# A change to a kernel

A Trainium2 kernel in Tile for eight cores. Each change is traced through the code before it is run; then its result is given, and at the end why.

## The inputs

From the reference program:

~~~python
D_MODEL = 1024
BATCH = 1
SEQ = 512
DEPTH = 1
HEAD_DIM = 64
POOL_WINDOWS = (2, 4, 8, 16)
POOL_WIDTH = D_MODEL // 4
POOL_GROUP = POOL_WIDTH // len(POOL_WINDOWS)
RWKV_WIDTH = 3 * D_MODEL // 8
RWKV_HEADS = RWKV_WIDTH // HEAD_DIM
DECAY_LORA = 64
ICLR_LORA = 64
GATE_LORA = 128
VRES_LORA = 32
RWKV_GN_EPS = 64e-5
RWKV_COLS = 3 * RWKV_WIDTH + DECAY_LORA + ICLR_LORA + GATE_LORA
MLSTM_WIDTH = D_MODEL - POOL_WIDTH - RWKV_WIDTH
MLSTM_HEADS = MLSTM_WIDTH // HEAD_DIM
MLSTM_CONV = 4
MLSTM_CHUNK = 64
MLSTM_COLS = 4 * MLSTM_WIDTH + 2 * MLSTM_HEADS
D_MIX = POOL_WIDTH + RWKV_WIDTH + MLSTM_WIDTH
D_IN = POOL_WIDTH + RWKV_COLS + MLSTM_COLS
N_EXPERTS = 32
TOP_K = 4
D_FF = D_MODEL
SWIGLU_LIMIT = 7.0
SWIGLU_ALPHA = 1.702
MOE_BLOCK = 256
LN_EPS = 1e-5
DEEPNORM_ALPHA = (2 * DEPTH) ** 0.25
DEEPNORM_BETA = (8 * DEPTH) ** -0.25
kernel_name = 'hybrid_pool_rwkv7_mlstm_moe_deepnorm'
F32 = jnp.float32
~~~

The reference program's inputs, by name, type and shape, before any split over the cores:

~~~text
x: bfloat16 [1, 512, 1024]
w_in: bfloat16 [1, 1024, 3212]
pool_w: bfloat16 [1, 4, 64, 64]
pool_scale: bfloat16 [1, 256]
rwkv_mu: bfloat16 [1, 1408]
rwkv_w0: bfloat16 [1, 384]
rwkv_w2: bfloat16 [1, 64, 384]
rwkv_a0: bfloat16 [1, 384]
rwkv_a2: bfloat16 [1, 64, 384]
rwkv_g2: bfloat16 [1, 128, 384]
rwkv_kk_scale: bfloat16 [1, 384]
rwkv_ka: bfloat16 [1, 384]
rwkv_rk: bfloat16 [1, 6, 64]
rwkv_lnx_g: bfloat16 [1, 384]
rwkv_lnx_b: bfloat16 [1, 384]
rwkv_v0: bfloat16 [0, 384]
rwkv_v1: bfloat16 [0, 1024, 32]
rwkv_v2: bfloat16 [0, 32, 384]
mlstm_conv_w: bfloat16 [1, 4, 768]
mlstm_conv_b: bfloat16 [1, 768]
mlstm_b_i: bfloat16 [1, 6]
mlstm_b_f: bfloat16 [1, 6]
mlstm_norm_g: bfloat16 [1, 384]
w_out: bfloat16 [1, 1024, 1024]
ln1_g: bfloat16 [1, 1024]
ln1_b: bfloat16 [1, 1024]
router_w: bfloat16 [1, 1024, 32]
router_b: bfloat16 [1, 32]
w_gate_up: bfloat16 [1, 32, 1024, 2048]
b_gate_up: bfloat16 [1, 32, 2048]
w_down: bfloat16 [1, 32, 1024, 1024]
b_down: bfloat16 [1, 32, 1024]
ln2_g: bfloat16 [1, 1024]
ln2_b: bfloat16 [1, 1024]
~~~

## The kernel

This version passes the check below. Parts that the changes do not touch are left out, as marked.

~~~python
import ml_dtypes
import numpy as np
import concourse.bass as bass
import concourse.tile as tile
from concourse import mybir
A = mybir.AluOpType
AF = mybir.ActivationFunctionType
F32 = mybir.dt.float32
BF = mybir.dt.bfloat16
ALPHA = 2.0 ** 0.25
CAP = 128
GROUPS = [list(range(8))]
def input_shard_spec():
    ax = ("core_a", "core_b", "hbm")
    return {
        "w_gate_up": (None, ax, None, None),
        "w_down": (None, ax, None, None),
        "b_gate_up": (None, ax, None),
    }
def _consts():
    p = np.arange(128)
    q, r = p // 64, p % 64
    same = (q[:, None] == q[None, :])
# ... lines 24 to 34 left out
    cols["iota"] = np.tile(np.arange(CAP)[None, :], (128, 1))
    cols["caus"] = le
    cols["rst"] = np.tile((np.arange(256) % 64 != 0)[None, :], (128, 1))
# ... lines 38 to 42 left out
    f["avg"] = 0.5 * (r[:, None] == r[None, :])
    def pack(d, dt):
        off, o = {}, 0
        for k, v in d.items():
            off[k] = (o, v.shape[1])
            o += v.shape[1]
        return off, np.concatenate([np.asarray(v, np.float32) for v in d.values()], 1).astype(dt)
# ... lines 50 to 59 left out
def kernel(tc, ins, outs, dbg=None):
    nc = tc.nc
    mm = nc.tensor.matmul
    act = nc.scalar.activation
    dve, pool_e, sc = nc.vector, nc.gpsimd, nc.scalar
# ... lines 65 to 70 left out
    def dump(name, ap):
        if dbg is not None and dbg.get("name") == name:
            nc.gpsimd.dma_start(out=dbg["out"](ap), in_=ap)
    ctxs = []
    def openp(name, space="sb", bufs=1, **kw):
        g = (tc.sbuf_pool if space == "sb" else tc.psum_pool)(name=name, bufs=bufs, **kw)
        ctxs.append(g)
        return g, g.__enter__()
    _perg, per = openp("per")
    _wpg, wp = openp("wts")
    dnp = None
    _psg, psp = openp("ps", "ps", bufs=8)
    def ps(name, dt=F32):
        return psp.tile([128, 512 if dt == F32 else 1024], dt, name=name, tag="ps")
    def bcast(ap, shape):
        return ap.to_broadcast(shape)
    cb = per.tile([128, ba.shape[1]], BF, name="cb")
    cf = per.tile([128, fa.shape[1]], F32, name="cf")
    def C(k):
        o, n = bo[k]
        return cb[:, o:o + n]
    def CF(k):
        o, n = fo[k]
        return cf[:, o:o + n]
    yall = per.tile([128, 8, 64], BF, name="yall")
    allh = per.tile([128, 4, 2, 512], BF, name="allh")
    gm = per.tile([128, 4, 4], F32, name="gm")
    hf = per.tile([128, 512], F32, name="hf")
    hb = per.tile([128, 512], BF, name="hb")
    lnp = per.tile([128, 4, 512], BF, name="lnp")
    rw = per.tile([128, 8, 32], F32, name="rw")
    rb = per.tile([128, 32], BF, name="rb")
    bgu_r = per.tile([64, 128], BF, name="bgu_r")
    bgu = per.tile([128, 64], F32, name="bgu")
    bgu1 = per.tile([128, 64], F32, name="bgu1")
    bdn = per.tile([32, 1024], BF, name="bdn")
    gT = per.tile([32, 64], BF, name="gT")
    prjA = wp.tile([128, 8192], BF, name="wgu", tag="wgu", bufs=6)
    prjB = wp.tile([128, 8192], BF, name="wgu", tag="wgu", bufs=6)
# ... lines 110 to 114 left out
    wo = wp.tile([128, 8, 1024], BF, name="wdn", tag="wdn", bufs=1)
    mixg, mx = openp("mix")
    tpg, tp = openp("tmp", bufs=2)
    pw = mx.tile([64, 138], BF, name="pw")
    cw = mx.tile([128, 5], BF, name="cw")
    mugd = mx.tile([128, 1], BF, name="mugd")
    bif = mx.tile([128, 2], BF, name="bif")
    rows = mx.tile([128, 3, 64], BF, name="rows")
    w2bd = mx.tile([128, 2, 128], BF, name="w2bd")
    g2 = mx.tile([128, 64], BF, name="g2")
    pwt = mx.tile([128, 2, 64], BF, name="pwt")
    psc = mx.tile([128, 2], BF, name="psc")
    rct = mx.tile([128, 2, 64], F32, name="rct")
    xr = mx.tile([128, 512], BF, name="xr")
    rwb = mx.tile([128, 8, 32], BF, name="rwb")
    w_in = ins["w_in"]
    ld = nc.sync.dma_start
# ... lines 132 to 136 left out
        ld(out=x_sb[:, b, :], in_=ins["x"][0, b * 128:(b + 1) * 128, :])
    la(out=cb[:], in_=cb_d[:, :])
    def wsl(o, n, dyn):
        src = w_in[0, :, bass.ds(h * dyn + o, n)] if dyn else w_in[0, :, o:o + n]
        return src.rearrange("(k p) n -> p k n", p=128)
    ld(out=Wh[:, :, 192:448], in_=wsl(R0 + 1152, 256, 0))
    for c0, o in ((64, R0 + 384), (0, R0), (128, R0 + 768)):
        ld(out=Wh[:, :, c0:c0 + 64], in_=wsl(o, 64, 64))
    for i in (2, 3, 0, 1):
        ld(out=Wh[:, :, 448 + 64 * i:512 + 64 * i], in_=wsl(Q0 + 384 * i, 64, 64))
    with nc.allow_non_contiguous_dma(reason="gate columns"):
        ld(out=Wg, in_=wsl(Q0 + 1536, 12, 0))
    ld(out=Wp[:], in_=wsl(0, 256, 0))
    def hsl(name):
        return ins[name][0, bass.ds(h * 64, 64)].unsqueeze(1)
    with nc.allow_non_contiguous_dma(reason="small params"):
# ... lines 153 to 163 left out
        for j, n in enumerate(("mlstm_b_i", "mlstm_b_f")):
            lg_(out=bif[:, j:j + 1], in_=ins[n][0, bass.ds(h, 1)].partition_broadcast(128))
        for j in range(2):
            lg_(out=cw[64 * j:64 * j + 64, 0:4], in_=ins["mlstm_conv_w"][0, :, bass.ds(h * 64 + 384 * j, 64)].rearrange("t c -> c t"))
            lg_(out=cw[64 * j:64 * j + 64, 4:5], in_=ins["mlstm_conv_b"][0, bass.ds(h * 64 + 384 * j, 64)].unsqueeze(1))
    def late_loads():
        ld(out=cf[:], in_=cf_d[:, :])
        for g in range(2):
            ld(out=pwt[64 * g:64 * g + 64, :, :], in_=ins["pool_w"][0, g:4:2, :, :].rearrange("j c d -> c j d"))
        ld(out=rct[:], in_=rc_d[bass.ds(pid, 1), :, :].rearrange("a p (j t) -> p (a j) t", j=2))
        with nc.allow_non_contiguous_dma(reason="small params"):
            ld(out=psc[:], in_=ins["pool_scale"][0, :].rearrange("(j c) -> c j", j=2))
        ld(out=g2[:], in_=ins["rwkv_g2"][0, :, bass.ds(h * 64, 64)])
        for j, n in enumerate(("rwkv_lnx_g", "rwkv_lnx_b", "mlstm_norm_g")):
            ld(out=rows[:, j, :], in_=ins[n][0, bass.ds(h * 64, 64)].partition_broadcast(128))
    def later_loads():
        ld(out=rwb[:], in_=ins["router_w"][0, :, :].rearrange("(k p) e -> p k e", p=128))
        for dh in range(2):
            ld(out=xr[64 * dh:64 * dh + 64, :], in_=ins["x"][0, bass.ds(pid * 64, 64), 512 * dh:512 * dh + 512])
        for j, n in enumerate(("ln1_g", "ln1_b", "ln2_g", "ln2_b")):
            for dh in range(2):
                ld(out=lnp[64 * dh:64 * dh + 64, j, :], in_=ins[n][0, 512 * dh:512 * dh + 512].partition_broadcast(64))
        ld(out=rb[:], in_=ins["router_b"][0, :].partition_broadcast(128))
        ld(out=bgu_r[:], in_=ins["b_gate_up"][0, :, :].rearrange("e (b f) -> (e b) f", f=128))
        ld(out=bdn[:], in_=ins["b_down"][0, :, :])
    wgu, wdn, wld = [None] * 4, [None] * 4, []
    def wdma(out, in_):
        i = nc.sync.dma_start(out=out, in_=in_)
        if len(wld) >= 6:
            tc.add_manual_dep(i.ins, wld[-6].ins.name, mybir.DependencyInfo(mybir.DependencyClass.Sync, mybir.DependencyReason.DATA), reason="throttle")
        wld.append(i)
    def load_gu(e):
        wgu[e] = []
        src = ins["w_gate_up"][0, e, :, :].rearrange("(k p) (t q n) -> p k t q n", p=128, t=2, q=2)
        for q in range(2):
            t = wp.tile([128, 8192], BF, name="wgu", tag="wgu", bufs=6)
            w = t[:].rearrange("p (k t n) -> p k t n", k=8, t=2)
            wgu[e].append(w)
            for k in range(0, 8, 2):
                for t_ in range(2):
                    wdma(w[:, k:k + 2, t_, :], src[:, k:k + 2, t_, q, :])
    def load_dn(e):
        t = wp.tile([128, 8, 1024], BF, name="wdn", tag="wdn", bufs=1) if e % 2 == 0 else wp2.tile([128, 8, 1024], BF, name="wdn", tag="wdn2")
        wdn[e] = t[:]
        src = ins["w_down"][0, e, :, :].rearrange("(k p) n -> p k n", p=128)
        for k in range(0, 8, 2):
            wdma(wdn[e][:, k:k + 2, :], src[:, k:k + 2, :])
    late_loads()
    load_gu(0)
    later_loads()
    wdma(wo[:, 0:2, :], ins["w_out"][0, 0:256, :].rearrange("(j p) n -> p j n", p=128))
    for g in range(2):
        for j in range(2):
            wdma(wo[64 * g:64 * g + 64, 2 + 3 * j:5 + 3 * j, :], ins["w_out"][0, 256 + 384 * g + 192 * j:448 + 384 * g + 192 * j, :].rearrange("(j p) n -> p j n", p=64))
    load_gu(1)
    man = tc.manual_schedule(engines={mybir.EngineType.Activation})
    f2 = lambda a: a.rearrange("p a b -> p (a b)")
    ident = C("ident")
    ALL = slice(0, 128)
    Hs = [slice(0, 64), slice(64, 128)]
    def t32(name, tag=None, dt=F32):
        return mx.tile([128, 4, 64], dt, name=name, tag=tag or name)
    def bdt(name, shape):
        t = mx.tile(shape, BF, name=name)
        dve.memset(t[:], 0.0)
        return t
# ... lines 230 to 233 left out
    eps = mx.tile([128, 4], F32, name="eps")
    for j, v in enumerate((64e-5, 1e-5, 1.0, float(15 * np.log(2.0)))):
        dve.memset(eps[:, j:j + 1], v)
    epl = per.tile([128, 1], F32, name="epl")
    dve.memset(epl[:], 1e-5)
    Va = mx.tile([128, 4, 65], BF, name="Va")
    dve.memset(Va[:, :, 64:65], 1.0)
    man.__enter__()
    nc.scalar.preload_act_table_set("exp_and_others")
    n_ev = 0
    for b in range(4):
        for kh in range(2):
            pt = ps("xt", BF)
            for k4 in range(4):
                k = kh * 4 + k4
                nc.tensor.transpose(pt[:, k4 * 128:(k4 + 1) * 128], x_sb[:, b, k * 128:(k + 1) * 128], ident)
            dst = xT[:, kh * 4:kh * 4 + 4, 16 + 128 * b:144 + 128 * b]
            src = pt[:, 0:512].rearrange("p (k t) -> p k t", k=4)
            if n_ev % 2:
                sc.copy(dst, src)
            else:
                dve.tensor_copy(dst, src)
            n_ev += 1
    pp = ps("par")
    mm(pp[:, 0:138], lhsT=C("dup")[0:64, :], rhs=pw[:], start=True, stop=True)
    par = mx.tile([128, 10], F32, name="par")
    dve.tensor_copy(par[:], pp[:, 0:10])
    for g in range(2):
        sc.copy(w2bd[Hs[g], :, Hs[g]], pp[Hs[g], 10:138].rearrange("p (j n) -> p j n", j=2))
    par2 = mx.tile([128, 10], F32, name="par2")
    dve.tensor_scalar(par2[:], par[:], -1.0, 1.0, op0=A.mult, op1=A.add)
    hpar = mx.tile([128, 10], F32, name="hpar")
    dve.tensor_scalar(hpar[:], par[:], 0.5, None, op0=A.mult)
    kab = mx.tile([128, 1], F32, name="kab")
    dve.tensor_scalar(kab[:], par[:, 8:9], -0.5, 1.0, op0=A.mult, op1=A.add)
    def win(k, s, n, w, stride=128):
        a = xT[:, k, s:s + w]
        return bass.AP(a.tensor, a.offset, [list(a.ap[0]), [stride, n], [1, w]])
    def proj_par(c0, name):
        pt = ps(name)
        v = pt[:, 0:260].rearrange("p (n w) -> p n w", n=4)
        for k in range(8):
            for q in range(2):
                mm(v[64 * q:64 * q + 64], lhsT=Wh[:, k, c0:c0 + 64], rhs=win(k, 15 + 64 * q, 4, 65), start=k == 0, stop=k == 7)
        return v
    def mix(v, i, out_list):
        t = tp.tile([128, 4, 64], F32, name="mixt", tag="mixt")
        act(t[:], v[:, :, 0:64], AF.Copy, scale=par[:, i:i + 1])
        for (o, s) in out_list:
            dve.scalar_tensor_tensor(o, v[s, :, 1:65], par2[s, i:i + 1], t[s], op0=A.mult, op1=A.add)
    wdp = proj_par(192, "wd")
    adp = proj_par(256, "ad")
    wdm = t32("wdm", dt=BF)
    mix(wdp, 3, [(wdm[:], ALL)])
    adm = t32("adm", dt=BF)
    mix(adp, 4, [(adm[:], ALL)])
    thb = t32("thb", dt=BF)
    act(thb[:], wdm[:], AF.Tanh)
    kp = proj_par(64, "k")
# ... lines 293 to 295 left out
    tw, ta = t32("tw"), t32("ta")
    act(f2(tw[:]), zp[:, 0:256], AF.Tanh, scale=0.5, bias=hpar[:, 5:6])
    act(f2(ta[:]), zp[:, 256:512], AF.Tanh, scale=0.5, bias=hpar[:, 6:7])
    km = t32("km")
    mix(kp, 1, [(km[:], ALL)])
    lw = t32("lw")
    cdec = -0.5 * float(np.exp(-0.5))
    dve.tensor_scalar(lw[:], tw[:], cdec, cdec, op0=A.mult, op1=A.add)
    G = t32("G")
    dve.tensor_tensor_scan(f2(G[:]), C("rst"), f2(lw[:]), 0.0, op0=A.mult, op1=A.add)
    Gm1 = t32("Gm1", "tw")
    pool_e.tensor_tensor(Gm1[:], G[:], lw[:], op=A.subtract)
    sqk = t32("sqk", dt=BF)
    act(sqk[:], km[:], AF.Square, scale=par[:, 7:8])
    rp = proj_par(0, "r")
    vp = proj_par(128, "v")
    sp_ = ps("ssum")
    mm(sp_[:, 0:256], lhsT=C("obd"), rhs=f2(sqk[:]), start=True, stop=True)
    kq = t32("kq")
    pool_e.tensor_scalar(kq[:], ta[:], hpar[:, 8:9], kab[:], op0=A.mult, op1=A.add)
    ssm = t32("ssm", "lw")
    rm = t32("rm")
    eP, eN, ePm = t32("eP"), t32("eN"), t32("ePm")
    mix(rp, 0, [(rm[:], ALL)])
    mix(vp, 2, [(Vbd[s, :, s], s) for s in Hs])
    dve.tensor_scalar(f2(ssm[:]), sp_[:, 0:256], 1e-24, None, op0=A.max)
    cwf = mx.tile([128, 5], F32, name="cwf")
    dve.tensor_copy(cwf[:], cw[:])
    gdp = mx.tile([128, 2], F32, name="gdp")
    dve.tensor_copy(gdp[:, 0:1], mugd[:])
    dve.tensor_scalar(gdp[:, 1:2], mugd[:], -1.0, 1.0, op0=A.mult, op1=A.add)
    sgd = mx.tile([128, 512], BF, name="sgd")
    def gate_proj(hf_):
        gp = ps("gd")
        for k in range(8):
            mm(gp[:, 0:257], lhsT=Wh[:, k, 320:448], rhs=xT[:, k, 15 + 256 * hf_:272 + 256 * hf_], start=k == 0, stop=k == 7)
        return gp
    def gate_gen(hf_):
        gp = gps[hf_]
        gt = tp.tile([128, 256], F32, name="gt", tag="mixt")
        act(gt[:], gp[:, 0:256], AF.Copy, scale=gdp[:, 0:1])
        dve.scalar_tensor_tensor(gt[:], gp[:, 1:257], gdp[:, 1:2], gt[:], op0=A.mult, op1=A.add)
        yield
        act(gt[:], gt[:], AF.Tanh, scale=0.5)
        pool_e.tensor_scalar(sgd[:, 256 * hf_:256 * hf_ + 256], gt[:], 0.5, 0.5, op0=A.mult, op1=A.add)
        yield
    QTm = mx.tile([64, 512], BF, name="QTm")
    KTm = mx.tile([64, 512], BF, name="KTm")
    def conv_proj(hf_):
        qp = ps("qk")
        for k in range(8):
            mm(qp[:, 0:259], lhsT=Wh[:, k, 448:576], rhs=xT[:, k, 13 + 256 * hf_:272 + 256 * hf_], start=k == 0, stop=k == 7)
        return qp
    def conv_gen(hf_):
        qp = qps[hf_]
        u = tp.tile([128, 256], F32, name="cu", tag="cu")
        act(u[:], qp[:, 0:256], AF.Identity, scale=cwf[:, 0:1], bias=cwf[:, 4:5])
        for i in range(1, 4):
            dve.scalar_tensor_tensor(u[:], qp[:, i:i + 256], cwf[:, i:i + 1], u[:], op0=A.mult, op1=A.add)
# ... lines 355 to 357 left out
        eu = tp.tile([128, 256], F32, name="eu", tag="cu")
        act(eu[:], u[:], AF.Tanh, scale=0.5)
        for d, s in ((QTm, Hs[0]), (KTm, Hs[1])):
            dve.scalar_tensor_tensor(d[:, 256 * hf_:256 * hf_ + 256], eu[s], 1.0, u[s], op0=A.add, op1=A.mult)
        yield
    for g in range(2):
        pool_e.tensor_copy(Wh[:, :, 704 + g:705 + g], Wg[:, :, bass.ds(h + 6 * g, 1)])
    so = t32("so")
    gif = mx.tile([128, 2, 4], F32, name="gif")
    biff = mx.tile([128, 2], F32, name="biff")
    pool_e.tensor_copy(biff[:], bif[:])
    v3s = []
    for j in range(2):
# ... lines 371 to 380 left out
    act(ePm[:], Gm1[:], AF.Exp)
    act(eN[:], G[:], AF.Exp, scale=-1.0)
    act(ssm[:], ssm[:], AF.Ln, scale=float(2.0 ** 30))
    act(ssm[:], ssm[:], AF.Exp, scale=-0.5, bias=eps[:, 3:4])
    act(eP[:], G[:], AF.Exp)
    kkn = t32("kkn")
# ... lines 387 to 389 left out
    for s in Hs:
        dve.scalar_tensor_tensor(ARbd[s, :, 0, s], kkn[s], -1.0, ePm[s], op0=A.mult, op1=A.mult)
        dve.scalar_tensor_tensor(Bbd[s, :, s], bb[s], 0.5, eN[s], op0=A.mult, op1=A.mult)
    pool_e.tensor_tensor(kq[:], km[:], kq[:], op=A.mult)
    for s in Hs:
        dve.tensor_tensor(ARbd[s, :, 1, s], rm[s], eP[s], op=A.mult)
        pool_e.tensor_tensor(Kbd[s, :, s], kq[s], eN[s], op=A.mult)
    ab = mx.tile([128, 4], F32, name="ab")
    for j in range(2):
        for g in range(2):
            dve.tensor_scalar(gif[:, g, 2 * j:2 * j + 2], v3s[j][:, :, 128 + g], biff[:, g:g + 1], None, op0=A.add)
    dve.scalar_tensor_tensor(ab[:], gif[:, 1, :], -1.0, gif[:, 1, :], op0=A.mult, op1=A.max)
    act(ab[:], ab[:], AF.Exp, scale=-1.0)
    act(ab[:], ab[:], AF.Ln, bias=eps[:, 2:3])
    nc.scalar.preload_act_table_set("exp_and_others")
    for j in range(2):
        act(so[:, 2 * j:2 * j + 2, :], v3s[j][:, :, 64:128], AF.Tanh, scale=0.5)
        sc.copy(Va[:, 2 * j:2 * j + 2, 0:64], v3s[j][:, :, 0:64])
    rmk = t32("rmk", "tw")
    pool_e.tensor_scalar(rmk[:], rm[:], par[:, 9:10], None, op0=A.mult)
    for s in Hs:
        pool_e.tensor_tensor(RKbd[s, :, s], rmk[s], kq[s], op=A.mult)
    for b_ in range(4):
        pool_e.tensor_scalar(so[:, b_, :], so[:, b_, :], 0.5, 0.5, op0=A.mult, op1=A.add)
    pool_e.tensor_tensor(so[:], so[:], rows[:, 2:3, :].to_broadcast([128, 4, 64]), op=A.mult)
    dump("G", G[:])
    Yc = mx.tile([128, 4, 128], BF, name="Yc")
    nst = mx.tile([128, 2, 4, 6], F32, name="nst")
    nmv = mx.tile([128, 2, 4, 2], F32, name="nmv")
    nrs = mx.tile([128, 2, 4], F32, name="nrs")
    def stats(y, p, j):
        dve.bn_stats(nst[:, j, p, :], y)
        dve.bn_aggr(nmv[:, j, p, :], nst[:, j, p, :])
    def rstd(j, p0, p1):
        act(nrs[:, j, p0:p1], nmv[:, j, p0:p1, 1], AF.Ln, bias=eps[:, j:j + 1])
        act(nrs[:, j, p0:p1], nrs[:, j, p0:p1], AF.Exp, scale=-0.5)
    def pool_gen():
        xo = mx.tile([128, 8, 80], BF, name="xo")
        pool_e.tensor_copy(xo[:], xT[:, :, bass.ds(pid * 64, 80)])
        yield
        pu = ps("pu")
# ... lines 431 to 433 left out
        u0 = mx.tile([128, 2, 80], F32, name="u0")
        sc.copy(u0[:].rearrange("p a b -> p (a b)"), pu[:, 0:160])
        s2 = mx.tile([128, 2, 80], F32, name="s2")
        s4 = mx.tile([128, 2, 80], F32, name="s4")
        s8 = mx.tile([128, 80], F32, name="s8")
        s16 = mx.tile([128, 80], F32, name="s16")
        pool_e.tensor_tensor(s2[:, :, 1:80], u0[:, :, 1:80], u0[:, :, 0:79], op=A.add)
        pool_e.tensor_tensor(s4[:, :, 3:80], s2[:, :, 3:80], s2[:, :, 1:78], op=A.add)
        yield
        pool_e.tensor_tensor(s8[:, 7:80], s4[:, 1, 7:80], s4[:, 1, 3:76], op=A.add)
        pool_e.tensor_tensor(s16[:, 15:80], s8[:, 15:80], s8[:, 7:72], op=A.add)
        dp = mx.tile([128, 2, 64], F32, name="dp")
        for j, g, srcw in ((0, 0, s2[0:64, 0, 16:80]), (0, 1, s4[64:128, 0, 16:80]), (1, 0, s8[0:64, 16:80]), (1, 1, s16[64:128, 16:80])):
            pool_e.tensor_tensor(dp[Hs[g], j, :], srcw, rct[Hs[g], j, :], op=A.mult)
        yield
        dpb = mx.tile([128, 2, 64], BF, name="dpb")
        pool_e.tensor_tensor(dpb[:], dp[:], u0[:, :, 16:80], op=A.subtract)
        pscf = mx.tile([128, 2], F32, name="pscf")
        pool_e.tensor_copy(pscf[:], psc[:])
        yield
        py = ps("py")
# ... lines 455 to 458 left out
        for j in range(2):
            act(yP[:, j, :], py[:, 64 * j:64 * j + 64], AF.Copy, scale=pscf[:, j:j + 1])
        yield
    yP = mx.tile([128, 2, 64], BF, name="yP")
    def ml_gen():
        lf = mx.tile([128, 4], F32, name="lf")
        dve.scalar_tensor_tensor(lf[:], gif[:, 1, :], 0.0, ab[:], op0=A.min, op1=A.subtract)
        pF = ps("pF")
        mm(pF[:, 0:4], lhsT=CF("triinc"), rhs=lf[:], start=True, stop=False, skip_group_check=True)
        for j in range(3):
            mm(pF[:, j + 1:4], lhsT=CF("onesf"), rhs=lf[:, j:j + 1].to_broadcast([128, 3 - j]), start=False, stop=j == 2, skip_group_check=True)
        yield
        Ft = mx.tile([128, 4], F32, name="Ft")
        dve.tensor_copy(Ft[:], pF[:, 0:4])
        beta = mx.tile([128, 4], F32, name="beta")
# ... lines 474 to 478 left out
        br = mx.tile([1, 512], F32, name="br", tag="t2kz")
        sc.copy(br[:], pB[0:1, :])
        yield
        mu = mx.tile([1, 512], F32, name="mu")
        dve.tensor_tensor_scan(mu[:], br[:], br[:], 0.0, op0=A.max, op1=A.max)
        pU = ps("pU")
        mm(pU[:], lhsT=CF("onesf")[0:1, :], rhs=mu[:], start=True, stop=True)
# ... lines 486 to 489 left out
        emt = mx.tile([128, 4], F32, name="emt")
        dve.tensor_tensor(emt[:], Ft[:], pmt[:, 0:4], op=A.add)
        act(emt[:], emt[:], AF.Exp, scale=-1.0)
        Em = mx.tile([128, 4, 512], BF, name="Em")
        ed = mx.tile([128, 4, 128], F32, name="ed", tag="t2k")
        for j in range(4):
            dve.tensor_scalar(ed[:, j, :], pU[:, 128 * j:128 * j + 128], beta[:, j:j + 1], 0.0, op0=A.subtract, op1=A.max)
        yield
        edb = mx.tile([128, 4, 128], BF, name="edb")
        act(edb[:], ed[:], AF.Exp, scale=-1.0)
        yield
        for j in range(4):
            pool_e.tensor_tensor(Em[:, j, 128 * j:128 * j + 128], edb[:, j, :], C("caus"), op=A.mult)
            if j < 3:
                act(Em[:, j, 128 * j + 128:512], pU[:, 128 * j + 128:512], AF.Exp, scale=-1.0, bias=beta[:, j:j + 1])
                yield
        pN = ps("pN")
        for j in range(4):
            pt = ps("sc")
            n = 512 - 128 * j
            mm(pt[:, 0:n], lhsT=KTm[:, 128 * j:128 * j + 128], rhs=QTm[:, 128 * j:512], start=True, stop=True)
# ... lines 511 to 518 left out
        dn = mx.tile([128, 4], F32, name="dn")
        act(dn[:], n3[:, :, 64], AF.Abs)
        dve.tensor_tensor(dn[:], dn[:], emt[:], op=A.max)
        dve.reciprocal(dn[:], dn[:])
        hm = t32("hm", "lw")
# ... lines 524 to 532 left out
    def ml_fin():
        rstd(1, 0, 4)
        for p in range(4):
            act(Yc[:, p, 64:128], hm_t[0][:, p, :], AF.Copy, scale=nrs[:, 1, p:p + 1])
    hm_t = [None]
    def side_gen():
        for g in (conv_gen(0), conv_gen(1), gate_gen(0), gate_gen(1), pool_gen()):
            yield from g
    ml, pg_ = ml_gen(), side_gen()
    def bg(n=1, which=None):
        for _ in range(n):
            try:
                next(which or ml)
            except StopIteration:
                pass
    msk = cb[:, bo["mus"][0]:bo["mus"][0] + 256].unsqueeze(1)
    SB = mx.tile([128, 4, 256], BF, name="SB")
    SK = mx.tile([128, 4, 256], BF, name="SK")
    pt = ps("scN")
    for p in range(4):
        mm(pt[:, 128 * p:128 * p + 128], lhsT=ARbd[:, p, 0, :], rhs=Bbd[:, p, :], start=True, stop=True, skip_group_check=True)
    N_ = tp.tile([128, 4, 128], BF, name="N_", tag="N_", bufs=1)
    dve.tensor_tensor(N_[:], pt[:].rearrange("p (a b) -> p a b", a=4), C("mls").unsqueeze(1).to_broadcast([128, 4, 128]), op=A.mult)
    for j in range(2):
        pt = ps("scB")
# ... lines 558 to 561 left out
    Vt = mx.tile([128, 4, 64], BF, name="Vt")
    Bt = mx.tile([128, 4, 128], BF, name="Bt")
    Kt = mx.tile([128, 4, 128], BF, name="Kt")
    pt = ps("vt")
    for p in range(4):
        mm(pt[:, 64 * p:64 * p + 64], lhsT=Vbd[:, p, :], rhs=C("i2"), start=True, stop=True, skip_group_check=True)
    sc.copy(f2(Vt[:]), pt[:, 0:256])
    for j in range(2):
        pt = ps("scK")
# ... lines 571 to 575 left out
    for p in range(4):
        mm(pR[:, 128 * p:128 * p + 64], lhsT=ARbd[:, p, 0, :], rhs=C("i2"), start=p == 0, stop=False, skip_group_check=True)
    for p in range(4):
        mm(pR[:, 128 * p + 64:128 * p + 128], lhsT=SK[:, p, 0:128], rhs=Vt[:, p, :], start=False, stop=True, skip_group_check=True)
    R = tp.tile([128, 4, 128], BF, name="R", tag="R")
    dve.tensor_copy(f2(R[:]), pR[:])
    curNT = SB[:, :, 0:128]
    curN = N_[:]
    def tmaj(T, S):
        pt = ps("tt")
        for p in range(4):
            mm(pt[:, 128 * p:128 * p + 128], lhsT=S[:, p, :], rhs=ident, start=True, stop=True, skip_group_check=True)
        sc.copy(f2(T[:]), pt[:])
    for lv in range(6):
        if lv < 5:
# ... lines 591 to 596 left out
        for p in range(4):
            mm(pR[:, 128 * p:128 * p + 128], lhsT=curNT[:, p, :], rhs=R[:, p, :], start=False, stop=lv == 5, skip_group_check=True)
        if lv < 5:
            nn = tp.tile([128, 2, 4, 128], BF, name="nn", tag="NN")
            sc.copy(nn[:, :, 0:2, :], pq[0][:].rearrange("p (a b c) -> p a b c", a=2, b=2))
            if lv % 2:
                sc.copy(nn[:, :, 2:4, :], pq[1][:].rearrange("p (a b c) -> p a b c", a=2, b=2))
            else:
                dve.tensor_copy(nn[:, :, 2:4, :], pq[1][:].rearrange("p (a b c) -> p a b c", a=2, b=2))
            curNT, curN = nn[:, 0], nn[:, 1]
        R = tp.tile([128, 4, 128], BF, name="R", tag="R")
# ... lines 608 to 614 left out
        if lv == 3:
# ... lines 616 to 620 left out
            PL = mx.tile([64, 8], F32, name="PL")
            dve.tensor_copy(PL[:], pL[0:64, 0:8])
            bon = mx.tile([128, 4], F32, name="bon")
            dve.tensor_copy(bon[:], pL[:, 16:20])
        if lv == 4:
            pS = ps("pS")
            for c in range(7):
                p, q = c // 2, c % 2
                mm(pS[0:64, 64 * c:64 * c + 64], lhsT=Kt[:, p, 64 * q:64 * q + 64], rhs=Vt[:, p, :], start=c == 0, stop=False, skip_group_check=True)
    MT = mx.tile([64, 4, 128], BF, name="MT")
    QT = mx.tile([64, 4, 128], BF, name="QT")
    St = mx.tile([64, 8, 64], BF, name="St")
    def s_terms(c):
        p, q = c // 2, c % 2
        mm(pS[0:64, 64 * c:64 * c + 64], lhsT=Bt[:, p, 64 * q:64 * q + 64], rhs=R[:, p, 64:128], start=False, stop=c == 0, skip_group_check=True)
    def s_step(c):
        p, q = c // 2, c % 2
        if c > 0:
            mm(pS[0:64, 64 * c:64 * c + 64], lhsT=MT[:, p, 64 * q:64 * q + 64], rhs=St[:, c, :], start=False, stop=True, skip_group_check=True)
        dve.tensor_scalar(St[:, c + 1, :], pS[0:64, 64 * c:64 * c + 64], PL[:, 4 * q + p:4 * q + p + 1], None, op0=A.mult)
    for _ in pg_:
# ... lines 642 to 645 left out
    for p in range(4):
        o = slice(128 * p, 128 * p + 128)
        mm(pM[0:64, o], lhsT=C("i2"), rhs=ident, start=True, stop=False, skip_group_check=True)
        mm(pM[0:64, o], lhsT=R[:, p, 0:64], rhs=Bt[:, p, :], start=False, stop=True, skip_group_check=True)
    sc.copy(f2(MT[:]), pM[0:64, :])
    for c in range(1, 4):
        s_terms(c)
    s_step(1)
    pQ = ps("pQ")
    for p in range(4):
        o = slice(128 * p, 128 * p + 128)
        mm(pQ[0:64, o], lhsT=C("i2"), rhs=ARbd[:, p, 1, :], start=True, stop=False, skip_group_check=True)
        mm(pQ[0:64, o], lhsT=R[:, p, 0:64], rhs=SB[:, p, 128:256], start=False, stop=True, skip_group_check=True)
    sc.copy(f2(QT[:]), pQ[0:64, :])
    s_step(2)
    pY = ps("pY")
    for p in range(4):
        mm(pY[:, 64 * p:64 * p + 64], lhsT=SK[:, p, 128:256], rhs=Vt[:, p, :], start=p == 0, stop=False, skip_group_check=True)
        mm(pY[:, 64 * p:64 * p + 64], lhsT=SB[:, p, 128:256], rhs=R[:, p, 64:128], start=False, stop=False, skip_group_check=True)
    pg = ps("pg")
    for p in range(4):
        mm(pg[:, 64 * p:64 * p + 64], lhsT=sgd[:, 128 * p:128 * p + 128], rhs=g2[:], start=True, stop=True, skip_group_check=True)
    bv = t32("bv", "eN")
    G1 = t32("G1", "tw")
    pool_e.tensor_tensor(bv[:], Vt[:], bon[:].unsqueeze(2).to_broadcast([128, 4, 64]), op=A.mult)
    pool_e.tensor_tensor(bv[:], bv[:], rows[:, 1:2, :].to_broadcast([128, 4, 64]), op=A.add)
    pgs = t32("pgs", "wdm32")
    sc.copy(f2(pgs[:]), pg[:, 0:256])
    nc.scalar.preload_act_table_set("natural_log_exp_and_others")
    pool_e.tensor_tensor(G1[:], pgs[:], rows[:, 0:1, :].to_broadcast([128, 4, 64]), op=A.mult)
    pool_e.tensor_tensor(bv[:], pgs[:], bv[:], op=A.mult)
    yt1 = t32("yt1", "ePm")
    def y_step(c):
        p, q = c // 2, c % 2
        mm(pY[64 * q:64 * q + 64, 64 * p:64 * p + 64], lhsT=QT[:, p, 64 * q:64 * q + 64], rhs=St[:, c, :], start=False, stop=True, skip_group_check=True)
    def y_pair(p):
        y = pY[:, 64 * p:64 * p + 64]
        stats(y, p, 0)
        rstd(0, p, p + 1)
        dve.scalar_tensor_tensor(yt1[:, p, :], y, nmv[:, 0, p, 0:1], G1[:, p, :], op0=A.subtract, op1=A.mult)
        dve.scalar_tensor_tensor(Yc[:, p, 0:64], yt1[:, p, :], nrs[:, 0, p:p + 1], bv[:, p, :], op0=A.mult, op1=A.add)
# ... lines 687 to 704 left out
    y_pair(3)
    pool_e.tensor_copy(rw[:], rwb[:])
    dump("Yc", Yc[:])
    man.__exit__(None, None, None)
    yT = mx.tile([128, 8, 64], BF, name="yT")
    pt = ps("yt", BF)
    for p in range(4):
        nc.tensor.transpose(pt[:, 128 * p:128 * p + 128], Yc[:, p, :], ident)
    dve.tensor_copy(yT[:].rearrange("p a b -> p (a b)"), pt[:, 0:512])
    load_gu(2)
    with tc.collective(replica_groups=GROUPS, shared_outs=[yall[:]], sems=1) as cc:
        inc = cc.remote_dma_broadcast_einops(yall[:], yT[:], remote_sem=cc.sems[0], rearrange="R p S f -> S p R f")
        cc.wait_inc(cc.sems[0], inc, acquire=[yall[:]])
    pm = ps("pm")
    for k in range(8):
        for dh in range(2):
            l = yP[:, k, :] if k < 2 else yall[:, k - 2, :]
            mm(pm[64 * dh:64 * dh + 64, :], lhsT=l, rhs=wo[:, k, 512 * dh:512 * dh + 512], start=k == 0, stop=k == 7)
    z = mx.tile([128, 512], F32, name="z", tag="t2kz")
    dve.scalar_tensor_tensor(z[:], xr[:], ALPHA, pm[:], op0=A.mult, op1=A.add)
    def layer_norm(zt, pl, name, gi, out_f, out_b):
        st = pl.tile([128, 6], F32, name=name + "s")
        mv = pl.tile([128, 4], F32, name=name + "m")
# ... lines 728 to 732 left out
        ms = pl.tile([128, 4], F32, name=name + "q")
        dve.tensor_copy(ms[:, 0:3], pa[:, 0:3])
        dve.scalar_tensor_tensor(ms[:, 3:4], ms[:, 0:1], ms[:, 0:1], ms[:, 2:3], op0=A.mult, op1=A.subtract)
        nv = pl.tile([128, 2], F32, name=name + "v")
        act(nv[:, 0:1], ms[:, 3:4], AF.Ln, scale=-1.0, bias=epl[:])
        act(nv[:, 1:2], nv[:, 0:1], AF.Exp, scale=-0.5)
        dve.scalar_tensor_tensor(zt[:], zt[:], ms[:, 0:1], lnp[:, gi, :], op0=A.subtract, op1=A.mult)
        dve.scalar_tensor_tensor(out_b[:], zt[:], nv[:, 1:2], lnp[:, gi + 1, :], op0=A.mult, op1=A.add)
# ... lines 741 to 743 left out
    dump("hf", hf[:])
    with tc.collective(replica_groups=GROUPS, shared_outs=[allh[:]], sems=1) as cc:
        inc = sum(cc.remote_dma_broadcast_einops(allh[:, :, dh, :], hb[64 * dh:64 * dh + 64, :], remote_sem=cc.sems[0], repeat="R (p i) f -> S (R p) i f", sizes={"p": 16}) for dh in range(2))
        cc.wait_inc(cc.sems[0], inc, acquire=[allh[:]])
    pt = ps("hT")
    for j in range(4):
        nc.tensor.transpose(pt[:, 128 * j:128 * j + 128], hf[:, 128 * j:128 * j + 128], CF("identf"))
    hT = mx.tile([128, 4, 128], F32, name="hT", tag="t2k")
    sc.copy(f2(hT[:]), pt[:])
    plg = ps("plg")
    for dh in range(2):
        for j in range(4):
            mm(plg[0:64, 0:32], lhsT=hT[:, j, 64 * dh:64 * dh + 64], rhs=rw[:, dh * 4 + j, :], start=(dh == 0 and j == 0), stop=(dh == 1 and j == 3))
    lg = mx.tile([64, 32], F32, name="lg")
    dve.tensor_tensor(lg[:], plg[0:64, 0:32], rb[0:64, :], op=A.add)
    t8 = mx.tile([64, 8], F32, name="t8")
    dve.max(t8[:], lg[:])
    nm = mx.tile([64, 1], F32, name="nm")
    dve.tensor_scalar(nm[:], t8[:, 0:1], -1.0, None, op0=A.mult)
    ge = mx.tile([64, 32], F32, name="ge")
    act(ge[:], lg[:], AF.Exp, bias=nm[:])
    gs = mx.tile([64, 2], F32, name="gs")
    dve.scalar_tensor_tensor(ge[:], lg[:], t8[:, 3:4], ge[:], op0=A.is_ge, op1=A.mult, accum_out=gs[:, 0:1])
    dve.reciprocal(gs[:, 1:2], gs[:, 0:1])
    gt_ = mx.tile([64, 32], F32, name="gt_")
    dve.tensor_scalar(gt_[:], ge[:], gs[:, 1:2], None, op0=A.mult)
    dump("gt", gt_[:])
    with tc.collective(replica_groups=GROUPS, shared_outs=[gm[:]], sems=1) as cc:
        inc = cc.remote_dma_broadcast_einops(gm[:], gt_[:], remote_sem=cc.sems[0], rearrange="R (p i) (S e) -> S (R p) i e", sizes={"p": 16})
        cc.wait_inc(cc.sems[0], inc, acquire=[gm[:]])
    pt = ps("gT")
    nc.tensor.transpose(pt[0:32, 0:64], gt_[:], CF("identf")[0:64, 0:64])
    sc.copy(gT[:], pt[0:32, 0:64])
    pt = ps("bg", BF)
    nc.tensor.transpose(pt[:, 0:64], bgu_r[:], ident[0:64, 0:64])
    dve.tensor_copy(bgu[:], pt[:, 0:64])
    dve.tensor_scalar(bgu1[:], bgu[:], 1.0, None, op0=A.add)
    for g_ in (tpg, mixg):
        g_.__exit__(None, None, None)
        ctxs.remove(g_)
    _wp2g, wp2 = openp("wts2")
    load_dn(0), load_dn(1)
    _, mp = openp("moe")
    zb = []
    for j in range(6):
        t = ps("zb")
        dve.memset(t[:], 0.0)
        zb.append(t)
    M = mp.tile([128, 4, 4], BF, name="M")
    dve.tensor_scalar(M[:], gm[:], 0.0, None, op0=A.is_gt)
    gmb = mp.tile([128, 4, 4], BF, name="gmb")
    dve.tensor_copy(gmb[:], gm[:])
    pr = ps("pr")
    f3 = lambda a: a.rearrange("p a b -> p (a b)")
    for i in range(4):
        mm(pr[:, 16:20], lhsT=C("ones"), rhs=M[:, i, :], start=i == 0, stop=i == 3, skip_group_check=True)
    mm(pr[:, 0:16], lhsT=C("tri"), rhs=f3(M[:]), start=False, stop=False, skip_group_check=True)
    for j in range(3):
        mm(pr[:, 4 * (j + 1):16].rearrange("p (a b) -> p a b", b=4), lhsT=C("ones"), rhs=M[:, j:j + 1, :].to_broadcast([128, 3 - j, 4]), start=False, stop=j == 2, skip_group_check=True)
    pos = mp.tile([128, 16], F32, name="pos")
    dve.tensor_scalar(pos[:], f3(M[:]), -4096.0, 4096.0, op0=A.mult, op1=A.add)
    dve.tensor_tensor(pos[:], pos[:], pr[:, 0:16], op=A.add)
    cnt = mp.tile([1, 4], mybir.dt.int32, name="cnt")
    dve.tensor_scalar(cnt[:], pr[0:1, 16:20], 1.0, float(CAP), op0=A.max, op1=A.min)
    pe = nc.tensor
    pman = tc.manual_schedule(engines={mybir.EngineType.PE})
    pman.__enter__()
    regs = []
    for e in range(4):
        v = pe.value_load(cnt[0:1, e:e + 1], min_val=1, max_val=CAP)
        sr = pe.shape_register(e)
        pe.move_shape([sr], [[(1, v)]])
        regs.append(sr)
    P = mp.tile([128, 4, 4, CAP], BF, name="P", tag="P")
    xe = mp.tile([128, 4, 8, CAP], BF, name="xe", tag="xe")
    PT = mp.tile([128, 4, 4, 128], BF, name="PT")
    gc = mp.tile([128, 4], F32, name="gc")
    for e in range(4):
        for i in range(4):
            dve.tensor_scalar(P[:, e, i, :], C("iota"), pos[:, 4 * i + e:4 * i + e + 1], None, op0=A.is_equal)
    def gather(e):
        for dh in range(2):
            pt = zb[4 + dh]
            for j in range(4):
                for i in range(4):
                    mm(pt[:, 128 * j:128 * j + 128].shape_from_register(regs[e]), lhsT=allh[:, i, dh, j * 128:j * 128 + 128], rhs=P[:, e, i, :].shape_from_register(regs[e]), start=i == 0, stop=i == 3, skip_group_check=True)
            d_ = xe[:, e, 4 * dh:4 * dh + 4, :].rearrange("p a b -> p (a b)")
            if dh:
                sc.copy(d_, pt[:])
            else:
                dve.tensor_copy(d_, pt[:])
    def selt(e):
        pt = ps("ptr", BF)
        for i in range(4):
            nc.tensor.transpose(pt[:, 128 * i:128 * i + 128], P[:, e, i, :], ident)
        sc.copy(f3(PT[:, e, :, :]), pt[:, 0:512])
        pg2 = ps("gc")
        for i in range(4):
            mm(pg2[:, 0:1], lhsT=P[:, e, i, :], rhs=gmb[:, i, e:e + 1], start=i == 0, stop=i == 3, skip_group_check=True)
        dve.tensor_copy(gc[:, e:e + 1], pg2[:, 0:1])
    oe = mp.tile([128, 4, 1024], BF, name="oe")
    _, ep = openp("ex", bufs=2)
    acs = [None] * 4
    def gu(e, qd):
        w = wgu[e][qd]
        if qd == 0:
            acs[e] = ep.tile([128, 8, CAP], BF, name="ac", tag="ac")
        pgl, pli = zb[2 * qd], zb[2 * qd + 1]
        for t_, pt_ in enumerate((pgl, pli)):
            for u in range(4):
                for k in range(8):
                    mm(pt_[:, 128 * u:128 * u + 128].shape_from_register(regs[e]), lhsT=w[:, k, t_, 128 * u:128 * u + 128], rhs=xe[:, e, k, :].shape_from_register(regs[e]), start=k == 0, stop=k == 7, skip_group_check=True)
        g = ep.tile([128, 4, 128], F32, name="g", tag="g")
        l = ep.tile([128, 4, 128], F32, name="l", tag="l", bufs=1)
        sg = ep.tile([128, 4, 128], F32, name="sg", tag="sg", bufs=1)
        for u in range(4):
            b = 16 * e + 4 * qd + u
            dve.tensor_scalar(g[:, u, :], pgl[:, 128 * u:128 * u + 128], bgu[:, b:b + 1], 7.0, op0=A.add, op1=A.min)
        act(sg[:], g[:], AF.Sigmoid, scale=1.702)
        for u in range(4):
            b = 16 * e + 8 + 4 * qd + u
            dve.tensor_scalar(l[:, u, :], pli[:, 128 * u:128 * u + 128], bgu1[:, b:b + 1], 8.0, op0=A.add, op1=A.min)
        dve.tensor_tensor(g[:], g[:], sg[:], op=A.mult)
        dve.scalar_tensor_tensor(acs[e][:, 4 * qd:4 * qd + 4, :], l[:], -6.0, g[:], op0=A.max, op1=A.mult)
    def down(e):
        for hf_ in range(2):
            po = ps("po")
            for f in range(8):
                mm(po[:], lhsT=acs[e][:, f, :], rhs=wdn[e][:, f, 512 * hf_:512 * hf_ + 512], start=f == 0, stop=f == 7)
            act(oe[:, e, 512 * hf_:512 * hf_ + 512], po[:], AF.Copy, scale=gc[:, e:e + 1])
    gather(0)
    gu(0, 0)
    gather(1)
    gu(0, 1)
    load_gu(3)
    selt(0)
    gu(1, 0)
    down(0)
    load_dn(2)
    gather(2)
    gu(1, 1)
    selt(1)
    gu(2, 0)
    down(1)
    load_dn(3)
    gather(3)
    gu(2, 1)
    selt(2)
    gu(3, 0)
    down(2)
    gu(3, 1)
    selt(3)
    pys = [zb[4], zb[5], zb[0], zb[1]]
    def comb(i, dh, es):
        fs = slice(512 * dh, 512 * dh + 512)
        for e in es:
            mm(pys[i][:], lhsT=PT[:, e, i, :], rhs=oe[:, e, fs], start=e == 0, stop=e == 3)
    for i in range(4):
        comb(i, 0, (0, 1, 2))
    down(3)
    yp = mp.tile([128, 4, 1024], BF, name="yp")
    rcv = mp.tile([128, 8, 512], BF, name="rcv", tag="xe2")
    with tc.collective(replica_groups=GROUPS, shared_outs=[rcv[:]], sems=2) as cc:
        for dh in range(2):
            fs = slice(512 * dh, 512 * dh + 512)
            for i in range(4):
                comb(i, dh, (3,) if dh == 0 else (0, 1, 2, 3))
                if i % 2:
                    sc.copy(yp[:, i, fs], pys[i][:])
                else:
                    dve.tensor_copy(yp[:, i, fs], pys[i][:])
            if dh == 0:
                pys = [zb[2], zb[3], zb[4], zb[5]]
            inc = cc.remote_dma_broadcast_einops(rcv[64 * dh:64 * dh + 64, :, :], yp[:, :, fs], remote_sem=cc.sems[dh], rearrange="R (S p) i f -> S (p i) R f", sizes={"p": 16})
        for dh in range(2):
            cc.wait_inc(cc.sems[dh], inc, acquire=[rcv[64 * dh:64 * dh + 64, :, :]])
    pman.__exit__(None, None, None)
    pz = ps("pz")
    for dh in range(2):
        mm(pz[64 * dh:64 * dh + 64, :], lhsT=gT[:], rhs=bdn[:, 512 * dh:512 * dh + 512], start=True, stop=False, skip_group_check=True)
    for r in range(8):
        mm(pz[:], lhsT=ident, rhs=rcv[:, r, :], start=False, stop=r == 7, skip_group_check=True)
    z2 = mp.tile([128, 512], F32, name="z2", tag="P")
    dve.scalar_tensor_tensor(z2[:], hf[:], ALPHA, pz[:], op0=A.mult, op1=A.add)
    ob = mp.tile([128, 512], BF, name="ob")
    layer_norm(z2, mp, "l2", 2, None, ob)
    fin = mp.tile([128, 8, 512], BF, name="fin", tag="xe")
    with tc.collective(replica_groups=GROUPS, shared_outs=[fin[:]], sems=2) as cc:
        for dh in range(2):
            s_ = slice(64 * dh, 64 * dh + 64)
            inc = cc.remote_dma_broadcast_einops(fin[s_], ob[s_], remote_sem=cc.sems[dh], repeat="R p f -> S p R f")
        for dh in range(2):
            s_ = slice(64 * dh, 64 * dh + 64)
            cc.wait_inc(cc.sems[dh], inc, acquire=[fin[s_]])
            o_ = outs[0][0, :, 512 * dh:512 * dh + 512].rearrange("(r t) f -> t r f", r=8)
            (nc.sync if dh else nc.scalar).dma_start(out=o_, in_=fin[s_])
    for g_ in reversed(ctxs):
        g_.__exit__(None, None, None)
~~~

## The check

Each version is built for the chip and then run in the instruction-level simulator with its race detector on. The run must end, and the outputs must be finite and agree with the reference within bounds. A version can fail by a data race, a semaphore race, a deadlock, NaN or inf, wrong values, a read of memory that it has not written, or a refusal by the build. The simulator fills memory that was never written with NaN and refuses most reads of bytes that still belong to an earlier tile. Tile gives a tile its slot at its first write; tiles of one tag take their slots in the order in which the code first writes them, while other ready work may be reordered; a deadlock over slots is found when the kernel is built.

## Change 1, to the kernel above

~~~diff
--- before.py
+++ after.py
@@ -805,7 +805,11 @@
     dve.tensor_tensor(pos[:], pos[:], pr[:, 0:16], op=A.add)
     cnt = mp.tile([1, 4], mybir.dt.int32, name="cnt")
     dve.tensor_scalar(cnt[:], pr[0:1, 16:20], 1.0, float(CAP), op0=A.max, op1=A.min)
+    ovf = mp.tile([1, 1], mybir.dt.int32, name="ovf")
+    dve.tensor_reduce(ovf[:], pr[0:1, 16:20], axis=mybir.AxisListType.X, op=A.max)
     pe = nc.tensor
+    yov = mp.tile([128, 2, 1024], BF, name="yov")
+    pool_e.memset(yov[:], 0.0)
     pman = tc.manual_schedule(engines={mybir.EngineType.PE})
     pman.__enter__()
     regs = []
@@ -893,27 +897,78 @@
     down(2)
     gu(3, 1)
     selt(3)
-    pys = [zb[4], zb[5], zb[0], zb[1]]
+    pys = {(0, 0): zb[4], (1, 0): zb[5], (2, 0): zb[0], (3, 0): zb[1], (0, 1): zb[2], (1, 1): zb[3], (2, 1): zb[4], (3, 1): zb[5]}
     def comb(i, dh, es):
         fs = slice(512 * dh, 512 * dh + 512)
         for e in es:
-            mm(pys[i][:], lhsT=PT[:, e, i, :], rhs=oe[:, e, fs], start=e == 0, stop=e == 3)
+            mm(pys[i, dh][:], lhsT=PT[:, e, i, :], rhs=oe[:, e, fs], start=e == 0, stop=e == 3, skip_group_check=True)
     for i in range(4):
         comb(i, 0, (0, 1, 2))
     down(3)
-    yp = mp.tile([128, 4, 1024], BF, name="yp")
+    for i in range(2):
+        comb(i, 1, (0,))
+    pman.__exit__(None, None, None)
+    OE = mybir.EngineType
+    rov = nc.values_load(ovf[0:1, 0:1], engines=(OE.PE, OE.Activation, OE.DVE, OE.SP), min_val=0, max_val=512)
+    with tc.If(rov > CAP):
+        xa = wp.tile([128, 8192], BF, name="wgu", tag="wgu", bufs=6)
+        hTo = xa[:, 0:4096].rearrange("p (k t) -> p k t", k=8)
+        aco = xa[:, 4096:8192].rearrange("p (k t) -> p k t", k=8)
+        wt = wp.tile([128, 8192], BF, name="wgu", tag="wgu", bufs=6)
+        w = wt[:].rearrange("p (k t n) -> p k t n", k=8, t=2)
+        wd_ = wp.tile([128, 8, 1024], BF, name="wdn", tag="wdn", bufs=1)
+        p0, p1 = ps("ov0"), ps("ov1")
+        g = ep.tile([128, 512], F32, name="g", tag="g")
+        l = ep.tile([128, 512], F32, name="l", tag="l", bufs=1)
+        sg = ep.tile([128, 512], F32, name="sg", tag="sg", bufs=1)
+        to = ep.tile([128, 2, 512], BF, name="g", tag="g")
+        gov = mp.tile([128, 16], F32, name="gov")
+        dve.scalar_tensor_tensor(gov[:], pos[:], float(CAP), f3(gm[:]), op0=A.is_ge, op1=A.mult)
+        for k in range(8):
+            for i in range(4):
+                mm(p0[:, 128 * i:128 * i + 128], lhsT=allh[:, i, k // 4, 128 * (k % 4):128 * (k % 4) + 128], rhs=ident, start=True, stop=True, skip_group_check=True)
+            dve.tensor_copy(hTo[:, k, :], p0[:])
+        for e in range(4):
+            src = ins["w_gate_up"][0, e, :, :].rearrange("(k p) (t q n) -> p k t q n", p=128, t=2, q=2)
+            for q in range(2):
+                for k in range(8):
+                    ld(out=w[:, k, :, :], in_=src[:, k, :, q, :])
+                for u in range(4):
+                    for t_, pt_ in enumerate((p0, p1)):
+                        for k in range(8):
+                            mm(pt_[:], lhsT=w[:, k, t_, 128 * u:128 * u + 128], rhs=hTo[:, k, :], start=k == 0, stop=k == 7)
+                    b = 16 * e + 4 * q + u
+                    dve.tensor_scalar(g[:], p0[:], bgu[:, b:b + 1], 7.0, op0=A.add, op1=A.min)
+                    act(sg[:], g[:], AF.Sigmoid, scale=1.702)
+                    dve.tensor_scalar(l[:], p1[:], bgu1[:, b + 8:b + 9], 8.0, op0=A.add, op1=A.min)
+                    dve.tensor_tensor(g[:], g[:], sg[:], op=A.mult)
+                    dve.scalar_tensor_tensor(aco[:, 4 * q + u, :], l[:], -6.0, g[:], op0=A.max, op1=A.mult)
+            ld(out=wd_[:], in_=ins["w_down"][0, e, :, :].rearrange("(k p) n -> p k n", p=128))
+            for i in range(4):
+                gv = gov[:, 4 * i + e:4 * i + e + 1]
+                for dh in range(2):
+                    fs = slice(512 * dh, 512 * dh + 512)
+                    po = p0 if dh == 0 else p1
+                    for f in range(8):
+                        mm(po[:], lhsT=aco[:, f, 128 * i:128 * i + 128], rhs=wd_[:, f, fs], start=f == 0, stop=f == 7)
+                    if i < 2:
+                        dve.tensor_scalar(to[:, dh, :], po[:], gv, None, op0=A.mult)
+                        mm(pys[i, dh][:], lhsT=ident, rhs=to[:, dh, :], start=False, stop=False, skip_group_check=True)
+                    else:
+                        dve.scalar_tensor_tensor(yov[:, i - 2, fs], po[:], gv, yov[:, i - 2, fs], op0=A.mult, op1=A.add)
+    pman = tc.manual_schedule(engines={mybir.EngineType.PE})
+    pman.__enter__()
+    yp = mp.tile([128, 4, 1024], BF, name="yp", tag="xe")
     rcv = mp.tile([128, 8, 512], BF, name="rcv", tag="xe2")
     with tc.collective(replica_groups=GROUPS, shared_outs=[rcv[:]], sems=2) as cc:
         for dh in range(2):
             fs = slice(512 * dh, 512 * dh + 512)
-            for i in range(4):
-                comb(i, dh, (3,) if dh == 0 else (0, 1, 2, 3))
-                if i % 2:
-                    sc.copy(yp[:, i, fs], pys[i][:])
+            for i in (0, 2, 1, 3):
+                comb(i, dh, (3,) if dh == 0 else (1, 2, 3) if i < 2 else (0, 1, 2, 3))
+                if i < 2:
+                    sc.copy(yp[:, i, fs], pys[i, dh][:])
                 else:
-                    dve.tensor_copy(yp[:, i, fs], pys[i][:])
-            if dh == 0:
-                pys = [zb[2], zb[3], zb[4], zb[5]]
+                    dve.tensor_tensor(yp[:, i, fs], pys[i, dh][:], yov[:, i - 2, fs], op=A.add)
             inc = cc.remote_dma_broadcast_einops(rcv[64 * dh:64 * dh + 64, :, :], yp[:, :, fs], remote_sem=cc.sems[dh], rearrange="R (S p) i f -> S (p i) R f", sizes={"p": 16})
         for dh in range(2):
             cc.wait_inc(cc.sems[dh], inc, acquire=[rcv[64 * dh:64 * dh + 64, :, :]])
~~~

### Trace

1. Hunks in order.
 - Before the PE block: `ovf` ([1,1] int32, `mp`) is reduced from `pr[0:1, 16:20]`; `yov` ([128,2,1024] BF) is zeroed by `pool_e`.
 - `pys` becomes a dict keyed (i, dh) over zb[0..5]; `comb` uses it with `skip_group_check=True`.
 - After `down(3)`, `comb(0,1,(0,))` and `comb(1,1,(0,))` run early; the PE manual schedule closes.
 - `rov` is loaded on PE, Activation, DVE and SP; a `tc.If(rov > CAP)` holds a dense path using tags "wgu", "wdn", "ps", "g", "l", "sg" and the new `gov`.
 - The manual schedule reopens; `yp` moves to tag "xe"; the copy loop takes order 0, 2, 1, 3, and i ≥ 2 adds `yov`.

2. Is `ovf` legal and written before its read? `dve.tensor_reduce(ovf[:], pr[0:1, 16:20], ...)` reads four PSUM floats along the free axis and writes one int32 to SBUF. VectorE may read PSUM, and the single tensor input obeys the one-PSUM-input rule. A maximum picks one of four whole numbers, at most 512, so no sum is rounded into int32. Columns 16:20 are written by the four ones-matmuls, and `cnt` reads the same columns. The registers load `ovf` after this write, and Tile tracks that SBUF dependency. The bounds 0 and 512 hold for counts over 512 tokens.

3. Does `yov` start defined? `pool_e.memset(yov[:], 0.0)` covers all 128×2×1024 elements in SBUF, which GpSimd may write. The later reads are `yov[:, i - 2, fs]` with i = 2, 3, so indices 0 and 1. If the branch is skipped, zeros are added. If it is taken, DVE adds to the same bytes. Both cases read written memory.

4. PSUM banks. Could two live partial sums share a zb? (0,0)→zb4, (1,0)→zb5, (2,0)→zb0 and (3,0)→zb1 are opened by `comb(i, 0, (0,1,2))`. (0,1)→zb2 and (1,1)→zb3 are opened by the early combs. That is six groups in six different banks. Before them, zb2 and zb3 were last written by `gu(3,1)` (2*qd = 2 and 3) and read by its DVE ops; these readers are traced earlier, so Tile orders the overwrite behind them. zb4/zb5 were last used by `gather(3)` and zb0/zb1 by `gu(3,0)`, also earlier.

5. The final loop by hand.
 - dh=0: i=0 adds e=3 to zb4, copied by ScalarE; i=2 adds to zb0, DVE adds `yov`; i=1 zb5; i=3 zb1.
 - dh=1: i=0 adds e=1,2,3 to zb2, whose e=0 came early with start=True.
 - i=2 opens zb4 with e=0, start=True, after the copy of (0,0); i=1 finishes zb3; i=3 opens zb5 after its copy.
 Each of the eight sums gets e = 0..3 once, with one start. The PSUM page of the Trainium skill says a first matmul clears bits over its own whole bank and quadrants, so starting in zb4 cannot clear zb2's bits. The changed `skip_group_check` alters no flag.

6. Do the PSUM slots suffice? Tag "ps" has 8 and the zb tiles hold 6. `down(3)` takes two `po` tiles, released by their activations. `ov0` and `ov1` come next and take the two free slots; after the If they are released, and `pz` comes later. No tile waits on one that waits on it.

7. SBUF slots inside the If. "wgu" has six: prjA, prjB, e0's two, e1's two; e2 replaces the projections, e3 replaces e0, and `xa`, `wt` replace e1, last read by `gu(1,1)`. That is traced well before. "wdn" has one slot: wo, e0, e2, then `wd_`, after `down(2)`. "g" has two slots, for `g` and `to`; `to` is 2×512×2 = 2048 bytes, equal to g's 512×4. `l` and `sg` replace finished single tiles. No cycle appears.

8. Space. `yp` formerly took 4×1024×2 = 8192 bytes of its own; xe is 4×8×128×2 = 8192, and fin 8×512×2 = 8192, so the shared tag does not grow. `yov` adds 4096 and `ovf`, `gov` are small. The total falls.

9. Tag "xe" now runs xe, yp, fin. `yp` is first written after the last `gu(3,1)` matmul reads xe. `fin` is written by remote cores: could one overwrite `yp` while its broadcast still reads it? The collective names `shared_outs=[fin[:]]`, and the slot passes only after accessors of `yp` release it, the two broadcasts among them. Receipt into `rcv` alone would not prove that local sends finished reading; the release of `yp` depends on all accessors, so it covers the sends. Tile's handling of ready signals is what this rests on.

10. The branch itself. Its instructions are PE matmuls, DVE ops, the `act` sigmoid and `ld` on sync; all four engines are in the `engines` tuple, and no `pool_e` call occurs inside. `rov > CAP` is a register comparison. Whether the builder also wants GpSimd to hold the register is not shown; the printed code gives no ground for a refusal. The If is scheduled as one unit, so its `ident` matmuls fall between the opening combs and the e=3 combs by their accesses to zb2..zb5.

11. If taken, are values right? `pos` is a rank where M=1 and at least 4096 where M=0; `gov` multiplies by `gm`, zero for the latter. Only ranks ≥ 128 get a gate, exactly those `P` drops. First trip: k=0 transposes allh[:, i, 0, 0:128] for four i into p0, all 512 columns. k=7 uses dh=1, columns 384:512. e=3, q=1, u=3 gives b=55, and b+8=63 stays inside 64. All of aco's eight rows are written before the down loop reads them. For i=3, `yov` index 1 is used.

12. Operand rules inside. `scalar_tensor_tensor` on `po` with `yov` has one PSUM input; `tensor_tensor` of pys and `yov` likewise. Matmuls are 512 columns into one bank, BF operands. The `w[:, k, :, :]` loads are [128,2,512] on both sides and fill all of `wt` over eight k.

13. Does reopening the manual schedule lose an order? The first span ends with the early combs, and the second starts with `comb(0,0,(3,))`. Any PE movement between is bounded by the data accesses to zb, oe and PT. `values_load` on PE touches only `ovf`.

14. Weighing: no printed line yields a race, wrong sum or unwritten read. The riskiest new access is the remote write into `fin` over `yp`'s bytes, closed by release on all accessors and `shared_outs`. The remaining doubt is the builder's acceptance of the conditional block on four engines. The forecast is that the version passes.

Verdict before the run: it passes the check (chance of passing: 70 in 100).

### Result

The version passed the check.

## Why change 1 passed

A near version deadlocked:

~~~text
concourse.bass_interp.DeadlockException: Deadlock detected!
Tile hTo_2216 (needed by I-2212, BassTileConditionalBlock from kernel.py::913) is waiting for a slot of tag 'ps' of pool 'ps' (bufs=8); only 6 of that tag's slots are held (by zb_1156, zb_1158, zb_1160, zb_1162, zb_1164, zb_1166), but this control-flow block can't start until as many are free as its body uses.
If the tiles on a line above must be live at the same time, raise bufs= for their tag or give some of them another tag.
Core 0, ins I-3534, InstMatmult from kernel.py::904 deadlocked waiting for instruction I-3451, InstMatmult from kernel.py::957 to start in instruction I-3534
[cut]
~~~

From that version to this one:

~~~diff
--- before.py
+++ after.py
@@ -915,45 +915,44 @@
         hTo = xa[:, 0:4096].rearrange("p (k t) -> p k t", k=8)
         aco = xa[:, 4096:8192].rearrange("p (k t) -> p k t", k=8)
+        wt = wp.tile([128, 8192], BF, name="wgu", tag="wgu", bufs=6)
+        w = wt[:].rearrange("p (k t n) -> p k t n", k=8, t=2)
+        wd_ = wp.tile([128, 8, 1024], BF, name="wdn", tag="wdn", bufs=1)
+        p0, p1 = ps("ov0"), ps("ov1")
+        g = ep.tile([128, 512], F32, name="g", tag="g")
+        l = ep.tile([128, 512], F32, name="l", tag="l", bufs=1)
+        sg = ep.tile([128, 512], F32, name="sg", tag="sg", bufs=1)
+        to = ep.tile([128, 2, 512], BF, name="g", tag="g")
         gov = mp.tile([128, 16], F32, name="gov")
         dve.scalar_tensor_tensor(gov[:], pos[:], float(CAP), f3(gm[:]), op0=A.is_ge, op1=A.mult)
         for k in range(8):
-            pt = ps("hTo", BF)
             for i in range(4):
-                nc.tensor.transpose(pt[:, 128 * i:128 * i + 128], allh[:, i, k // 4, 128 * (k % 4):128 * (k % 4) + 128], ident)
-            dve.tensor_copy(hTo[:, k, :], pt[:, 0:512])
+                mm(p0[:, 128 * i:128 * i + 128], lhsT=allh[:, i, k // 4, 128 * (k % 4):128 * (k % 4) + 128], rhs=ident, start=True, stop=True, skip_group_check=True)
+            dve.tensor_copy(hTo[:, k, :], p0[:])
         for e in range(4):
             src = ins["w_gate_up"][0, e, :, :].rearrange("(k p) (t q n) -> p k t q n", p=128, t=2, q=2)
             for q in range(2):
-                wt = wp.tile([128, 8192], BF, name="wgu", tag="wgu", bufs=6)
-                w = wt[:].rearrange("p (k t n) -> p k t n", k=8, t=2)
                 for k in range(8):
                     ld(out=w[:, k, :, :], in_=src[:, k, :, q, :])
                 for u in range(4):
-                    pgl, pli = ps("ogl"), ps("oli")
-                    for t_, pt_ in enumerate((pgl, pli)):
+                    for t_, pt_ in enumerate((p0, p1)):
                         for k in range(8):
                             mm(pt_[:], lhsT=w[:, k, t_, 128 * u:128 * u + 128], rhs=hTo[:, k, :], start=k == 0, stop=k == 7)
                     b = 16 * e + 4 * q + u
-                    g = ep.tile([128, 512], F32, name="g", tag="g")
-                    l = ep.tile([128, 512], F32, name="l", tag="l", bufs=1)
-                    sg = ep.tile([128, 512], F32, name="sg", tag="sg", bufs=1)
-                    dve.tensor_scalar(g[:], pgl[:], bgu[:, b:b + 1], 7.0, op0=A.add, op1=A.min)
+                    dve.tensor_scalar(g[:], p0[:], bgu[:, b:b + 1], 7.0, op0=A.add, op1=A.min)
                     act(sg[:], g[:], AF.Sigmoid, scale=1.702)
-                    dve.tensor_scalar(l[:], pli[:], bgu1[:, b + 8:b + 9], 8.0, op0=A.add, op1=A.min)
+                    dve.tensor_scalar(l[:], p1[:], bgu1[:, b + 8:b + 9], 8.0, op0=A.add, op1=A.min)
                     dve.tensor_tensor(g[:], g[:], sg[:], op=A.mult)
                     dve.scalar_tensor_tensor(aco[:, 4 * q + u, :], l[:], -6.0, g[:], op0=A.max, op1=A.mult)
-            wt = wp.tile([128, 8, 1024], BF, name="wdn", tag="wdn", bufs=1)
-            ld(out=wt[:], in_=ins["w_down"][0, e, :, :].rearrange("(k p) n -> p k n", p=128))
+            ld(out=wd_[:], in_=ins["w_down"][0, e, :, :].rearrange("(k p) n -> p k n", p=128))
             for i in range(4):
                 gv = gov[:, 4 * i + e:4 * i + e + 1]
                 for dh in range(2):
                     fs = slice(512 * dh, 512 * dh + 512)
-                    po = ps("po")
+                    po = p0 if dh == 0 else p1
                     for f in range(8):
-                        mm(po[:], lhsT=aco[:, f, 128 * i:128 * i + 128], rhs=wt[:, f, fs], start=f == 0, stop=f == 7)
+                        mm(po[:], lhsT=aco[:, f, 128 * i:128 * i + 128], rhs=wd_[:, f, fs], start=f == 0, stop=f == 7)
                     if i < 2:
-                        to = ep.tile([128, 512], BF, name="l", tag="l", bufs=1)
-                        dve.tensor_scalar(to[:], po[:], gv, None, op0=A.mult)
-                        mm(pys[i, dh][:], lhsT=ident, rhs=to[:], start=False, stop=False, skip_group_check=True)
+                        dve.tensor_scalar(to[:, dh, :], po[:], gv, None, op0=A.mult)
+                        mm(pys[i, dh][:], lhsT=ident, rhs=to[:, dh, :], start=False, stop=False, skip_group_check=True)
                     else:
                         dve.scalar_tensor_tensor(yov[:, i - 2, fs], po[:], gv, yov[:, i - 2, fs], op0=A.mult, op1=A.add)
~~~

The place most likely to break was the conditional block's demand for slots of tag "ps". That tag has 8 slots. `zb` holds 6 across the `If`, because `pys` maps all six to sums that are opened before it and finished after it. Two remain.

The rule comes from the near version's message: "this control-flow block can't start until as many are free as its body uses". That body called `ps` anew in its loops: `ps("hTo", BF)` 8 times, `ps("ogl"), ps("oli")` 32 times as a pair, and `ps("po")` 32 times, or 104 tiles. The message names an `hTo` tile and the six `zb` holders. The number of slots demanded is not printed, but it must exceed the two free ones. The six holders cannot be released first, since combs after the block still need `zb`. The line pairing I-3534 with I-3451 is likely a consequence.

Here `p0, p1 = ps("ov0"), ps("ov1")` asks for exactly two slots, and every loop reuses them. The other tags also fit: "g" takes `g` and `to` of 2, "wgu" takes `xa` and `wt` of 6, and "wdn", "l" and "sg" take one of one each.

Whether the branch was taken in the run is not printed.

On a chip. No chip run of this version is shown, and a pass in the simulator leaves that open.

The trace in hindsight. Step 6 decided it: six `zb` plus `ov0` and `ov1` fill the 8 slots. It counted by tile lifetimes; the rule that the whole block needs its slots free at its start is known only from the message, and the count satisfies it. Step 12 has a false phrase, "Matmuls are 512 columns": those filling `p0` from `allh` write 128 columns each, `p0[:, 128 * i:128 * i + 128]`, still inside one bank. Step 10 left the builder's acceptance of the four-engine block open, and the pass settles that. Step 9 rested on a guess about release and ready signals; the result shows no race there. The values of step 11 inside the branch stay not run as far as the printed result shows.

To carry over. When a `tc.If` block is added while PSUM tiles stay live across it, count the slots of each tag that its body uses against those free at its start; tiles allocated once before its loops and reused keep that demand small.
